# A change to a kernel

A Trainium2 kernel in raw Bass. Each change is traced through the code before it is run; then its result is given, and at the end why.

## The inputs

From the reference program:

~~~python
D_MODEL = 1024
BATCH = 1
SEQ = 512
DEPTH = 1
CHUNK = 64
Q_BLOCK = 128
HEAD_DIM = 64
N_HEADS_SB = 8
N_HEADS_FOX = 8
D_SB = N_HEADS_SB * HEAD_DIM
D_FOX = N_HEADS_FOX * HEAD_DIM
N_BRANCH = 2
IN_SIZES = (D_SB, D_SB, D_SB, D_SB,
            D_FOX, D_FOX, D_FOX, D_FOX,
            N_HEADS_FOX,
            N_BRANCH * D_MODEL)
D_IN = sum(IN_SIZES)
EPS = 1e-6
NEG_BIG = -1e30
QBLK = 128
MEM_LEN = 256
POOL_WIDTH = D_MODEL // 4
POOL_GROUPS = 4
POOL_GDIM = POOL_WIDTH // POOL_GROUPS
POOL_WINDOWS = (2, 4, 8, 16)
RWKV_WIDTH = D_MODEL // 4
RWKV_HEAD = 64
RWKV_HEADS = RWKV_WIDTH // RWKV_HEAD
D_DECAY_LORA = 64
D_AAA_LORA = 64
D_GATE_LORA = 128
RWKV_COLS = 3 * RWKV_WIDTH + D_DECAY_LORA + D_AAA_LORA + D_GATE_LORA
RWKV_SPLITS = tuple(int(i) for i in np.cumsum(
    [RWKV_WIDTH, RWKV_WIDTH, RWKV_WIDTH, D_DECAY_LORA, D_AAA_LORA]))
RWKV_GN_EPS = 64e-5
DIFF_WIDTH = D_MODEL // 2
DIFF_HEADS = 4
DIFF_VDIM = DIFF_WIDTH // DIFF_HEADS
XA_HEADS = 4
def setup_inputs(seed=0):
    out = dict(first_inputs(seed))
    for name, value in second_inputs(seed + 1).items():
        if name != "x":
            out[name + "_2"] = value
    return out
def setup_inputs(seed=0):
    import zlib
    import numpy as np
    out = dict(_drawn_inputs(seed))
    spreads = {}
    factors = {'norm_g': 5.339,
     'b_gate': 8.0,
     'mix_norm_g_2': 2.917,
     'pool_scale_2': 7.451,
     'rwkv_w2_2': 6.956,
     'rwkv_a0_2': 5.845,
     'rwkv_k_k_2': 6.152,
     'rwkv_k_a_2': 4.048,
     'rwkv_ln_w_2': 8.0,
     'rwkv_ln_b_2': 8.0,
     'diff_q_norm_2': 6.779,
     'diff_k_norm_2': 6.87,
     'diff_lk1_2': 4.647,
     'diff_lk2_2': 5.248,
     'diff_subln_2': 5.928,
     'xa_norm_g_2': 8.0,
     'mem_norm_g_2': 8.0,
     'xa_q_norm_2': 8.0,
     'xa_k_norm_2': 8.0,
     'ffn_norm_g_2': 12.575,
     'ffn_conv_b_2': 17.718}
    for name, (base, spread) in spreads.items():
        noise = np.random.default_rng([zlib.crc32(name.encode()), seed]).standard_normal(out[name].shape)
        drawn = base * np.exp(spread * noise) if base else spread * noise
        out[name] = __import__('jax').numpy.asarray(drawn.astype(out[name].dtype))
    for name, factor in factors.items():
        out[name] = (out[name] * factor).astype(out[name].dtype)
    return out
~~~

## The kernel

This version passes the check below. Parts that the changes do not touch are left out, as marked.

~~~python
from contextlib import ExitStack
import numpy as np
import concourse.bass as bass
from concourse import mybir
F32 = mybir.dt.float32
F32R = mybir.dt.float32r
BF16 = mybir.dt.bfloat16
ACT = mybir.ActivationFunctionType
ALU = mybir.AluOpType
P = 128
T = 512
D = 1024
KD = D // P
NB = T // P
HEAD = 64
HEADS = 8
FFN = 2816
KF = FFN // P
# ... lines 19 to 28 left out
CHUNK = 64
# ... lines 30 to 39 left out
HI = 2
# ... lines 41 to 48 left out
UP_PLAIN = 3
UP = 2 * (KF // 2 - UP_PLAIN)
STREAM = 63 + 2 * UP_PLAIN
DOWN_K = KF // 2
DOWN_N = T // 2
DOWN_PAIRS = KD // 2
DOWN_W = DOWN_K * P
A11, A12, A21, A22 = range(4)
S1, S2, S3, S4 = range(4)
FORMS = 7
P1, R5, P3, P6, R7, Q4, P2 = range(FORMS)
DOWN = FORMS * DOWN_PAIRS
DOWN_RAW, DOWN_HI = 5, 4
KH, TH = KD // 2, T // 2
UP_W = KH * P
UP_STEPS = [[(c, f) for c, fs in ((i, (P1, R5)), (i - 1, (Q4, P3)), (i, (R7, P6, P2))) if 0 <= c < UP for f in fs]
            for i in range(UP + 1)]
UP_STEPS[UP - 1] = [(c, f) for c, fs in ((UP - 1, (P1, R5, R7, P6)), (UP - 2, (Q4, P3)), (UP - 1, (P2,))) for f in fs]
UP_SEQ = [piece for step in UP_STEPS for piece in step]
UP_N = len(UP_SEQ)
UP_PAIRS = UP_N // 2
PAIR_RAW, PAIR_HI = 6, 4
# ... lines 71 to 76 stand in the diff
MADE = [key for m in range(2 * UP_PLAIN, KF) for key in [("gact", m)] + [("T1", k) for k in second_of_first(m)]] + \
    [(t, g) for t in ("T2", "T3", "T4") for g in range(4)]
GROUPS = ((0, 3), (3, 6), (6, 9), (9, 11))
PARAM_COLS = {}
_at = 0
for _n, _c in (("c", 8), ("b_ada", 24), ("norm_g", 8), ("b_gate", 16), ("final_g", 8), ("mix_g", 8),
               ("pool_scale", 2), ("mu", 8), ("w0", 2), ("a0", 2), ("k_k", 2), ("k_a", 2), ("r_k", 2),
               ("ln_w", 2), ("ln_b", 2), ("dq_g", 1), ("dk_g", 1), ("lq", 2), ("lk", 2), ("subln", 1),
               ("xa_g", 8), ("mem_g", 8), ("xq_g", 2), ("xk_g", 2), ("ffn_g", 8), ("conv_w", 66),
               ("conv_b", 22), ("b_forget", 1), ("lora", 256), ("g2", 256), ("pool_w", 256)):
# ... lines 87 to 140 left out
def build(nc, x_in, mem_in, params_in, consts_in, ada_in, stream_in, with_f_in, down_in, up_in, out, x2_kept, kx_kept, vx_kept, nF_kept, sums_kept, up_sums):
    with ExitStack() as ctx:
        sems = {}
        def sem(name):
            if name not in sems:
                sems[name] = ctx.enter_context(nc.semaphore(name))
            return sems[name]
        class Ring:
# ... lines 149 to 152 left out
            def use(self, banks):
                self.banks = banks
                self.turn = 0
# ... lines 156 to 166 left out
            def full(self, eng, key):
                eng.wait_ge(self.filled, self.ids[key][0] + 1)
                return bank[self.ids[key][1]]
            def out(self, key):
                return moved[self.ids[key][1]]
            def wait_out(self, eng, key):
                eng.wait_ge(moved[self.ids[key][1]], self.ids[key][2])
# ... lines 174 to 184 left out
            def full(self, eng, key):
                eng.wait_ge(self.filled, self.ids[key][0] + 1)
                return two_banks[self.ids[key][1]]
# ... lines 188 to 196 left out
        def sb_both(name, *dims):
            with nc.sbuf_tensor(name, [P, int(np.prod(dims))], F32) as plain:
# ... lines 199 to 206 left out
        xres = sb("xres", KD, T)
        h_raw, h_lo = sb_both("h", KD, T)
        h_high, h_hi = sb_both("h_high", KD, T)
        sums = sb("sums", 4, T)
        sq, acc, rms = sums[:, 0:2, :], sums[:, 2, :], sums[:, 3, :]
# ... lines 212 to 218 left out
        with nc.sbuf_tensor("arena", [P, ARENA], F32) as arena:
# ... lines 220 to 224 left out
        def at_r(name, a, *dims):
            n = int(np.prod(dims))
            assert a + n <= ARENA, (a, n)
            with ExitStack() as held:
                if a:
                    held.enter_context(nc.sbuf_tensor(name + "_below", [P, a], F32))
                part = held.enter_context(nc.sbuf_tensor(name, [P, n], F32R))
            return view(part[:, :], dims)
        def par(name, j=0, n=1):
            a = PARAM_COLS[name][0] + j
            return params[:, a:a + n]
# ... lines 236 to 246 left out
        def ones(n, rows=P):
# ... lines 248 to 255 left out
        qb, kb, vb = at(6144, 4, T), at(8192, 4, T), at(10240, 4, T)
# ... lines 257 to 318 left out
        first_raw, first_lo = at(KF * T, DOWN_K, DOWN_N), at_r("first_low", KF * T, DOWN_K, DOWN_N)
        SPARE = KF * T + 2 * quad
        second_lo = at_r("second_low", SPARE, DOWN_K, DOWN_N)
        t_hi = [at_r("t0_high", KF * T + quad, DOWN_K, DOWN_N), at_r("t1_high", SPARE + quad, DOWN_K, DOWN_N)]
# ... lines 323 to 325 left out
        q11, q12, q21, q22 = (quarter(gact_raw, i, n) for i in range(2) for n in range(2))
        l11, l12, l21, l22 = (quarter(gact_lo, i, n) for i in range(2) for n in range(2))
        form_raw = [q11, q11, q22, q11, q12, first_raw, q21]
        form_lo = [first_lo, second_lo, l22, l11, l12, first_lo, l21]
# ... lines 330 to 337 left out
        th_raw = [h11, ts_raw[0], h22, ts_raw[1], h12, ts_raw[2], h21]
        th_lo = [hl11, ts_lo[0], hl22, ts_lo[1], hl12, ts_lo[2], hl21]
        th_hi = [hh11, ts_hi[0], hh22, ts_hi[1], hh12, ts_hi[2], hh21]
        kept1, kept2, kept3 = ([sums[:, i, TH * p:TH * (p + 1)] for p in range(2)] for i in range(3))
        conv_in = at(SPARE + KH * TH * 6, 3, T + 2)
# ... lines 343 to 349 left out
        M = Ring("main", [0, 1, 2, 3])
# ... lines 351 to 362 left out
        chunk_end = []
# ... lines 364 to 395 left out
        UP_BANK = {P1: 0, P6: 0, R5: 1, P3: 1, R7: 2, Q4: 2, P2: 3}
        def up_bank_no(c, f):
            return 4 * (1 - c % 2) + UP_BANK[f]
        def up_bank(c, f):
            return bank[up_bank_no(c, f)][:, 0:TH]
        def up_tile(c, half):
# ... lines 402 to 410 stand in the diff
        def split_at(f, g):
            return g + 1 if f == 0 else DOWN_K + len(GROUPS) * (f - 1) + g + 1
        DOWN_SLOT = [1, 2, 0, 3, 4]
        DOWN_FREE = [104, 108, UP_N, UP_N, UP_N]
        DOWN_HI_SLOT = [1, 0, 2, 3]
        DOWN_HI_FREE = [108, UP_N, UP_N, UP_N]
        FROM_POOL = tuple(i for i in range(DOWN) if i % DOWN_PAIRS == 0)
# ... lines 418 to 425 left out
        def down_hi(i):
            s = DOWN_HI_SLOT[i % DOWN_HI]
            return slot_of(w_hi, s, DOWN_W) if s < HI else h_slots[2][s - HI][:, 0:DOWN_W]
# ... lines 429 to 458 left out
        def _(pe):
# ... lines 460 to 655 left out
            def side(i):
                tile, part = divmod(i, 2)
                key, m = ("vb", tile) if tile < 4 else ("zb", tile - 4) if tile < 8 else ("g", tile - 8)
# ... lines 659 to 797 left out
            def products(o, col, lhs, rhs, signal=None):
                for c in range(NB):
                    for hh, p in QUADS:
                        rows, tok = slice(HEAD * hh, HEAD * (hh + 1)), slice(P * c + CHUNK * p, P * c + CHUNK * (p + 1))
                        mm(o[hh][CHUNK * p:CHUNK * (p + 1), col + CHUNK * c:col + CHUNK * (c + 1)], lhs[rows, tok],
                           rhs[rows, tok], True, True, signal if (c, hh, p) == (NB - 1, 1, 0) else None)
            def squared(o, lhs, rhs, signal):
                for c in range(NB):
                    for hh, p in QUADS:
                        rows, col = slice(CHUNK * p, CHUNK * (p + 1)), 256 * hh + CHUNK * c
# ... lines 808 to 813 left out
            def crossed(o, col, parts, signal=None, first=lambda c: True, skip=False):
                for c in range(NB):
                    for n, (lhs, rhs) in enumerate(parts):
                        for hh, p in QUADS:
                            rows = slice(CHUNK * p, CHUNK * (p + 1))
# ... lines 819 to 821 left out
            def twisted(o, col, lhs, rhs, outward, signal=None):
                for c in range(NB):
                    for hh, p in ((0, 0), (0, 1), (1, 1 - outward), (1, outward)):
                        near, far = slice(CHUNK * p, CHUNK * (p + 1)), slice(CHUNK * (p ^ hh), CHUNK * ((p ^ hh) + 1))
                        rows, cols = (near, far) if outward else (far, near)
# ... lines 827 to 902 left out
            for c in range(1, NCH):
# ... lines 904 to 908 left out
                if c < NCH - 1:
                    o = C[1].take(pe, ("S", c))
                    for j in range(2):
                        for hh in range(2):
                            rows = slice(HEAD * hh, HEAD * (hh + 1))
# ... lines 914 to 917 left out
                for j in range(2):
                    for hh in range(2):
                        rows = slice(HEAD * hh, HEAD * (hh + 1))
# ... lines 921 to 928 left out
            def mixed_in(pair, first, last):
                if first == 0:
# ... lines 931 to 933 left out
                    pe.wait_ge(sem("weights_split"), PIECES * len(chunk_end))
                slot, hi, lo = mixed_banks[pair][0:3]
                for mi in range(2):
                    o, cols = mixed_banks[pair][3 + mi], slice(P * mi, P * (mi + 1))
                    for n in range(first, last):
                        k = MIX_ORDER[n]
                        if k in POOL_SPLITS:
                            pe.wait_ge(sem("heads_split"), POOL_SPLITS.index(k) + 1)
                        else:
                            pe.wait_ge(sem("mixers_split"), MIX_SPLITS.index(k) + 1)
# ... lines 944 to 1002 left out
                    project("xq", 1, KD, h, T, first=KD - 1)
                if i == 4:
                    head_sum(XA_HEADS - 1)
# ... lines 1006 to 1012 stand in the diff
                    for mi in range(2):
                        o = M.take(pe, ("up", 2 * j + mi, half))
                        for k in range(KD):
# ... lines 1016 to 1024 left out
                    chunk_end[-1] = ("up", 2 * j + 1, half)
            M.use([4, 5, 6, 7, 0, 1, 2, 3])
            for n, (c, f) in enumerate(UP_SEQ):
                if f == P6:
                    pe.wait_ge(sem("up_copied"), 2 * c + 1)
                elif f == Q4:
                    pe.wait_ge(sem("product_moved"), moved_at(c, SUM3))
                elif f == P3:
                    pe.wait_ge(sem("product_moved"), moved_at(c, C22))
                elif c < 2:
                    M.take(pe, ("up", c, f, "bank"))
                elif f == P1:
                    pe.wait_ge(sem("up_copied"), 2 * (c - 2) + 2)
                else:
                    pe.wait_ge(sem("product_moved"), moved_at(c - 2, {R5: C12, R7: C21, P2: C11}[f]))
                q = n // 2
                if q in PAIRS_POOL:
                    pe.wait_ge(sem("piece_low_pool"), 2 * PAIRS_POOL.index(q) + n % 2 + 1)
                elif n % 2 == 0:
                    pe.wait_ge(sem("piece_low"), PAIRS_DVE.index(q) + 1)
                if c == 0:
                    pe.wait_ge(sem("token_split"), T_ORDER.index(f) + 1)
                whi, wlo = (piece_of(v, n).rearrange("p (k n) -> p k n", k=KH) for v in (pair_hi, pair_lo))
                o = up_bank(c, f)
                for k in range(KH):
# ... lines 1050 to 1053 left out
                    mm(o, wlo[:, k, :], right[0], False, last, sem("product_done") if last else None, skip=True)
            for i in range(DOWN):
                f, p = down_form(i)
                if f in DOWN_BEFORE:
                    pe.wait_ge(sem("product_moved"), MOVED_UP + DOWN_PAIRS * DOWN_BEFORE[f] + p + 1)
                else:
                    pe.wait_ge(sem("product_moved"), moved_at(UP - 2 + f, C12))
                o = down_bank(i)
                whi, wlo = (v(i).rearrange("p (k n) -> p k n", k=DOWN_K) for v in (down_hi, down_lo))
                for k in range(DOWN_K):
# ... lines 1064 to 1066 left out
                    elif i in FROM_POOL and k % 3 == 0:
                        pe.wait_ge(sem("piece_low_pool"), 2 * len(PAIRS_POOL) + len(GROUPS) * FROM_POOL.index(i) + g + 1)
                    if p == 0 and f == 0:
                        pe.wait_ge(sem("forms_split"), split_at(f, k))
                    elif p == 0 and k % 3 == 0:
                        pe.wait_ge(sem("forms_split"), split_at(f, g))
# ... lines 1073 to 1076 left out
                    mm(o, wlo[:, k, :], right[0], False, last, sem("product_done") if last else None, skip=True)
            assert len(chunk_end) == STREAM
        @block.scalar
        def _(act):
            links = [0]
            def link(ins):
                links[0] += 1
                ins.then_inc(sem("act_link"), 1)
                act.wait_ge(sem("act_link"), links[0])
            chunks = [0]
            def full(key):
                return (F if key in F.ids else M).full(act, key)
# ... lines 1089 to 1113 left out
                    act.wait_ge(sem("product_done"), 2 * (q - PAIR_HI) + 2)
# ... lines 1115 to 1117 left out
                act.wait_ge(sem("product_done"), DOWN_HI_FREE[i] if i < DOWN_HI else UP_N + i - DOWN_HI + 1)
# ... lines 1119 to 1177 left out
            def first_high(first, last):
                for k in range(first, last):
                    act.wait_ge(sem("h_raw"), k + 1)
# ... lines 1181 to 1232 left out
            def silu(tag, m):
# ... lines 1234 to 1239 left out
                link(nc.scalar.activation(e, gated[tag][:, m, :], ACT.Exp, scale=-1.0))
# ... lines 1241 to 1253 left out
            for m in range(4):
                move(("qa", m), qa[:, m, :], scale=HEAD ** -0.5)
                split_after(m)
            for _ in range(2):
# ... lines 1258 to 1263 stand in the diff
            act.wait_ge(sem("keys_kept"), 32)
            for m in range(4):
                silu("a", m)
            for m in range(4):
# ... lines 1268 to 1273 left out
                .then_inc(M.out("f"), 1)
            M.wait_out(act, "f")
            link(nc.scalar.activation(fa, fx, ACT.Abs))
            link(nc.scalar.activation(fa, fa, ACT.Exp, scale=-1.0))
# ... lines 1278 to 1283 stand in the diff
                    c, half = divmod(m, 2)
                    move(("vb", m), vb[:, 2 * half:2 * half + 2, 256 * c:256 * (c + 1)],
                         lambda o: o.rearrange("p (b n) -> p b n", b=2), F)
                else:
                    move(("zb", m - 4), gated["b"][:, m - 4, :], None, F)
            def stick_step(i):
                if i % 2 == 0 and 2 <= i <= N:
                    side_out(i // 2 - 1)
                if i < N:
# ... lines 1293 to 1297 left out
                    link(nc.scalar.activation(e, o[:, :, 0:end], ACT.Abs))
                    link(nc.scalar.activation(e, e, ACT.Exp, scale=-1.0))
# ... lines 1300 to 1358 left out
            for i in range(2 * N + LAG):
                if i < N + 2:
                    stick_step(i)
                if i == N + 1:
                    act.wait_ge(sem("silu"), 8)
                    act.dma_start(nF_bc[1], nF_kept[2:4, :].partition_broadcast(P)).then_inc(sem("nF1_loaded"), 16)
                if i >= N:
# ... lines 1366 to 1371 stand in the diff
            for _ in range(2):
                split_weights()
            for m in range(KD):
                act.wait_ge(sem("merged_raw"), m + 1)
# ... lines 1376 to 1378 left out
            def between_blocks(k):
                act.wait_ge(sem("h_raw"), KD + k + 1)
                high(h_hi[:, k, :], h_raw[:, k, :], sem("h_hi"))
                split_after(k)
            squares(2, xres, T, lambda k: M.wait_out(act, ("wo", k)), between_blocks)
            act.dma_start(at(MIX_AT, DIFF_COL - MIX_COL), consts_in[:, MIX_COL:DIFF_COL]).then_inc(sem("mix_loaded"), 16)
# ... lines 1385 to 1390 stand in the diff
                for key, dst, bias, power in (("rw", decay[j], npar("w0", j), con("neg_half")),
                                              ("ra", avec[j], npar("a0", j), 0.0)):
                    o = M.full(act, (key, j))
                    nc.scalar.activation(dst, o, ACT.Exp, scale=-1.0, bias=bias).then_inc(M.out((key, j)), 1)
# ... lines 1395 to 1464 left out
            for i, nat in enumerate((vnat, knat, bnat, anat)):
                move(("nat", 0, i), nat[0], four)
            dq_inverse(7)
            for i, nat in enumerate((vnat, knat, bnat, anat)):
                move(("nat", 1, i), nat[1], four)
# ... lines 1470 to 1475 stand in the diff
            def dv_out(first, last):
                for i in range(first, last):
                    c, b = divmod(i, NB)
# ... lines 1479 to 1554 left out
            act.dma_start(xres, x2_kept).then_inc(sem("x2_back"), 16)
# ... lines 1556 to 1577 left out
            def before_queries(k):
                act.wait_ge(sem("h_raw"), 2 * KD + k + 1)
                high(h_hi[:, k, :], h_raw[:, k, :], sem("h_hi"))
                if k != 1:
                    split_after(k)
            squares(4, xres, T, lambda k: M.wait_out(act, ("wo2", k)), before_queries)
# ... lines 1584 to 1627 left out
            def before_ffn(k):
                act.wait_ge(sem("h_raw"), 3 * KD + k + 1)
                high(hf_hi[k], hf_raw[:, k, :], sem("h_hi"))
                split_after(k)
            squares(5, xres, T, lambda k: M.wait_out(act, ("xo", k)), before_ffn)
            inverse_rms(5, T)
            nc.scalar.preload_act_table_set("gelu_and_others")
            def gelu(m):
                act.wait_ge(sem("conv"), m + 1)
                nc.scalar.activation(gact_raw[:, m, :], gact_raw[:, m, :], ACT.Gelu).then_inc(sem("gelu"), 1)
            def first_high_of(m):
                if m < DOWN_K:
                    if m < 2 * UP_PLAIN:
                        M.wait_out(act, ("up", m, 1))
                    else:
# ... lines 1643 to 1649 stand in the diff
                act.wait_ge(sem("product_done"), up_at(c, f))
                if c >= 2:
                    act.wait_ge(sem("product_moved"), moved_at(c - 2, C11 if f == P1 else C12))
                to = kept1 if f == P1 else kept2
# ... lines 1654 to 1676 stand in the diff
                for c, f in step:
                    if n and UP_SEQ[n - 1][1] in (P1, P6):
                        keep(*UP_SEQ[n - 1])
                    if n % 2 == 0:
# ... lines 1681 to 1683 left out
                    if i == 0:
                        if f == P2:
                            for m in range(4, 6):
                                first_high_of(m)
                    elif i % 2 == 1:
                        if f == (R7 if i < UP - 1 else P2):
                            tap(up_tile(i - 1, 0))
                        if f == (P6 if i < UP - 1 else P2):
                            tap(up_tile(i - 1, 1))
                    else:
                        if f == (P1 if i < UP else Q4):
# ... lines 1695 to 1704 left out
            def form_high(f):
                act.wait_ge(sem("product_done"), UP_N + DOWN_PAIRS * (f - 1))
                for g, (first, last) in enumerate(GROUPS):
                    act.wait_ge(sem("forms_made"), {R5: made_at("T1", DOWN_K - 1), P6: made_at("T2", g), R7: made_at("T3", g),
                                                    Q4: made_at("T4", g)}.get(f, made_at("gact", KF - 1)))
                    high(t_hi[f % 2][:, first:last, :], form_raw[f][:, first:last, :], sem("forms_hi"))
# ... lines 1711 to 1718 left out
        def _(dve):
            links = [0]
            tt, ts, stt = nc.vector.tensor_tensor, nc.vector.tensor_scalar, nc.vector.scalar_tensor_tensor
            def link(ins):
                links[0] += 1
                ins.then_inc(sem("dve_link"), 1)
                dve.wait_ge(sem("dve_link"), links[0])
# ... lines 1726 to 1736 left out
            def low(lo, raw, hi, done):
                return tt(lo, raw, hi.bitcast(F32), ALU.subtract).then_inc(done, 1)
# ... lines 1739 to 1743 left out
            def low_h(n, k, lo, raw, hi):
                dve.wait_ge(sem("h_hi"), KD * n + k + 1)
                low(lo[:, k, :], raw[:, k, :], hi[:, k, :], sem("h_ready"))
            dve.wait_ge(sem("params_loaded"), 16)
            ts(nparams[:, :], params[:, 0:NCOLS], -1.0, None, ALU.mult).then_inc(sem("negated"), 1)
            tt(small[:, 0:2], par("lq", 0, 2), par("lk", 0, 2), ALU.mult).then_inc(sem("lam_products"), 1)
# ... lines 1750 to 1752 left out
            for k in range(KD):
                dve.wait_ge(sem("memory_hi"), k + 1)
                stt(memn_lo[:, k, :], mem_raw[:, k, :], par("mem_g", k), memn_hi[:, k, :].bitcast(F32),
                    ALU.mult, ALU.subtract).then_inc(sem("memory_ready"), 1)
            for k in range(KD):
                add_square(0, k, MEM)
            def keys_out(first, last):
                for m in range(first, last):
                    o = M.full(dve, ("kx", m))
                    tt(kx0[:, m, :], o[:, 0:MEM], rms[:, 0:MEM], ALU.mult).then_inc(M.out(("kx", m)), 1)
# ... lines 1763 to 1797 left out
                        .then_inc(sem("h_raw"), 1)
# ... lines 1799 to 1928 left out
                    ts(h_raw[:, m, :], xres[:, m, :], gmix[:, m:m + 1], None, ALU.mult).then_inc(sem("h_raw"), 1)
# ... lines 1930 to 1986 left out
            for j in range(2):
# ... lines 1988 to 1997 left out
                for part in range(2):
                    rows = slice(64 * part, 64 * part + 64)
# ... lines 2000 to 2120 left out
                    ins.then_inc(C[1].out(("S", c)) if j else sem("state0"), 1)
# ... lines 2122 to 2124 left out
            for j in range(2):
                o = MEANS.full(dve, ("ymean", j))
                tt(tA[j], tA[j], o, ALU.subtract).then_inc(MEANS.out(("ymean", j)), 1)
# ... lines 2128 to 2135 left out
            for n, k in enumerate(MIX_SPLITS):
                dve.wait_ge(sem("mixers_hi"), len(POOL_SPLITS) + n + 1)
                low(mix_lo[k], ycat03[:, k, :] if k < 4 else mix_raw[k - 4], mix_hi[k], sem("mixers_split"))
            dve.wait_ge(sem("x2_back"), 16)
            def queries_input(m):
                if m < KD:
                    M.wait_out(dve, ("wo2", m))
                    ts(h_raw[:, m, :], xres[:, m, :], par("xa_g", m), None, ALU.mult).then_inc(sem("h_raw"), 1)
# ... lines 2144 to 2156 left out
            def query_out(m):
# ... lines 2158 to 2160 left out
                tt(qx[:, m, :], o, rms[:, :], ALU.mult).then_inc(M.out(("xq", m)), 1)
# ... lines 2162 to 2167 left out
            def memory_weights(n):
                if 0 <= n < N:
# ... lines 2170 to 2172 left out
                    ts(w, w, small[:, 14 + n % 3:15 + n % 3], None, ALU.mult).then_inc(sem("xa_w"), 1)
            def memory_step(i):
# ... lines 2175 to 2185 left out
                for n in (i - 5, i - 6):
                    if 0 <= n < N and n % NB == NB - 1:
                        m = 2 * (n // NB) + i - 5 - n
                        dve.wait_ge(sem("xa_hi"), m + 1)
                        low(ox_lo[m // 4][:, m % 4, :], ox_raw[m // 4][:, m % 4, :], ox_hi[:, m, :], sem("xa_split"))
# ... lines 2191 to 2201 left out
            def ffn_input(m):
                if m < KD:
                    M.wait_out(dve, ("xo", m))
                    ts(hf_raw[:, m, :], xres[:, m, :], par("ffn_g", m), None, ALU.mult).then_inc(sem("h_raw"), 1)
                if m >= 1:
                    dve.wait_ge(sem("h_hi"), 3 * KD + m)
                    low(hf_lo[:, m - 1, :], hf_raw[:, m - 1, :], hf_hi[m - 1], sem("h_ready"))
# ... lines 2209 to 2225 stand in the diff
                dve.wait_ge(sem("gelu"), m + 1)
                link(tt(gact_raw[:, m, :], gact_raw[:, m, :], rms[:, :], ALU.mult))
                o = M.full(dve, ("up", m, 1))
                tt(gact_raw[:, m, :], o, gact_raw[:, m, :], ALU.mult).then_inc(M.out(("up", m, 1)), 1)
            def first_form(m):
                if m < DOWN_K:
                    dve.wait_ge(sem("forms_hi"), m + 1)
                    low(form_lo[0][:, m, :], q11[:, m, :], t_hi[0][:, m, :], sem("forms_split"))
                for k in second_of_first(m):
                    dve.wait_ge(sem("forms_split"), split_at(0, k))
                    tt(q11[:, k, :], q11[:, k, :], q12[:, k, :], ALU.subtract).then_inc(sem("forms_made"), 1)
            def low_pair(q):
                if q in PAIRS_DVE:
                    dve.wait_ge(sem("piece_hi"), q + 1)
                    low(pair_lo(q), pair_raw(q), pair_hi(q), sem("piece_low"))
            def to_tile(c, half, side):
                cols = slice(TH * side, TH * (side + 1))
                m = up_tile(c, half)
                return other[:, half, cols] if c % 2 else conv_in[:, m % 3, 2:T + 2][:, cols]
            def down_low(i):
# ... lines 2246 to 2268 stand in the diff
                    dve.wait_ge(sem("gelu"), m + 1)
                    if half == 0:
                        dve.wait_ge(sem("product_moved"), moved_at(c, C12))
# ... lines 2272 to 2281 stand in the diff
            dve.wait_ge(sem("token_made"), KD + 2)
            stt(ts_raw[1], h22, -1.0, ts_raw[0], ALU.mult, ALU.subtract).then_inc(sem("token_made"), 1)
            dve.wait_ge(sem("token_made"), KD + 3)
            tt(ts_raw[2], h21, ts_raw[1], ALU.add).then_inc(sem("token_made"), 1)
# ... lines 2286 to 2305 stand in the diff
            n = 0
            for i, step in enumerate(UP_STEPS):
                for c, f in step:
                    if n:
# ... lines 2310 to 2326 stand in the diff
            up_out(UP_N - 1)
            down_low(1)
            gact_out(UP - 1)
            def tile_of(p, half, first=0, last=T):
                return xres[:, 2 * p + half, first:last]
            def to_output(v, o, op):
                return tt(v, v, o, op)
            def down_out(i):
                f, p = down_form(i)
                dve.wait_ge(sem("product_done"), UP_N + i + 1)
                if f:
                    dve.wait_ge(sem("product_moved"), MOVED_UP + i - DOWN_PAIRS + 1)
# ... lines 2339 to 2343 left out
                if f == P6:
                    to_output(c12, o, ALU.add)
                    both = tile_of(p, 1).rearrange("q (a n) -> q a n", a=2)
                    ins = to_output(both, o.unsqueeze(1).broadcast_to([P, 2, DOWN_N]), ALU.subtract)
                else:
                    c, op = {P1: (c11, ALU.add), R5: (c22, ALU.subtract), P3: (c12, ALU.add), R7: (c22, ALU.add),
                             Q4: (c21, ALU.add), P2: (c11, ALU.add)}[f]
                    ins = to_output(c, o, op)
                ins.then_inc(sem("product_moved"), 1)
            for i in range(DOWN):
                f, g = down_form(i + DOWN_PAIRS)
                if i:
                    down_out(i - 1)
                if i == 0:
                    down_low(2)
                down_low(i + 3)
# ... lines 2360 to 2380 stand in the diff
            def low_weights(first, last):
                for c in range(first, last):
                    n = width_of(c) // PIECES
                    for i in range(PIECES):
                        cols = slice(n * i, n * (i + 1))
                        pool.wait_ge(sem("weights_hi"), PIECES * c + i + 1)
                        nc.gpsimd.tensor_tensor(lo_of(c)[:, cols], raw_of(c)[:, cols], hi_of(c)[:, cols].bitcast(F32),
# ... lines 2388 to 2397 stand in the diff
                    pool.dma_start(sums_kept[to, p], down_in[what, p], accum_op=ALU.add, max_dma_last_dim=4 * DOWN_W)\
                        .then_inc(sem("sums_added"), 16)
            def add_up(to, what, copied):
                pool.wait_ge(sem("sums_copied"), 16 * copied)
                for p in range(DOWN_PAIRS):
# ... lines 2403 to 2435 stand in the diff
            for j in range(2):
# ... lines 2437 to 2443 stand in the diff
                for j in range(2):
                    if lv == 1:
                        pool.wait_ge(sem(f"A_moved{j}"), 1)
# ... lines 2447 to 2449 left out
            for n, k in enumerate(POOL_SPLITS):
                if n == len(POOL_SPLITS) - 1:
                    low_weights(core, core + 1)
                pool.wait_ge(sem("mixers_hi"), n + 1)
# ... lines 2454 to 2460 stand in the diff
            ins.then_inc(sem("conv_zero"), 1)
            low_weights(up + HI, STREAM)
            for q in PAIRS_POOL:
                pool.wait_ge(sem("piece_hi"), q + 1)
                for n in (2 * q, 2 * q + 1):
                    nc.gpsimd.tensor_tensor(piece_of(pair_lo, n), piece_of(pair_raw, n), piece_of(pair_hi, n).bitcast(F32),
                                            ALU.subtract).then_inc(sem("piece_low_pool"), 1)
            for i in FROM_POOL:
                pool.wait_ge(sem("piece_hi"), UP_PAIRS + i + 1)
                for first, last in GROUPS:
                    cols = slice(P * first, P * last)
                    nc.gpsimd.tensor_tensor(down_lo(i)[:, cols], down_raw(i)[:, cols], down_hi(i)[:, cols].bitcast(F32),
                                            ALU.subtract).then_inc(sem("piece_low_pool"), 1)
        @block.sync
        def _(sp):
# ... lines 2476 to 2501 left out
            sp.dma_start(xres[:, :, :], x_in).then_inc(sem("x_loaded"), 16)
# ... lines 2503 to 2528 left out
            sp.wait_ge(sem("sums_added"), 8 * 16 * DOWN_PAIRS)
            for n, (c, f) in enumerate(UP_SEQ):
                q = n // 2
                if n % 2 == 0:
# ... lines 2533 to 2535 left out
                    else:
                        sp.wait_ge(sem("product_done"), 2 * (q - PAIR_RAW) + 2)
                sp.dma_start(piece_of(pair_raw, n), up_from[f][c]).then_inc(pair_loaded(q)[0], 16)
            down_from = [down_in[A11], sums_kept[S1], sums_kept[S4], sums_kept[S2], sums_kept[S3], down_in[A22], down_in[A12]]
            for i in range(DOWN):
                f, p = down_form(i)
                sp.wait_ge(sem("product_done"), DOWN_FREE[i] if i < DOWN_RAW else UP_N + i - DOWN_RAW + 1)
                sp.dma_start(down_raw(i), down_from[f][p]).then_inc(down_loaded(i)[0], 16)
            for f, half in ((Q4, 1), (P2, 0)):
                for p in range(DOWN_PAIRS):
                    m = 2 * p + half
                    sp.wait_ge(sem("product_moved"), MOVED_UP + DOWN_PAIRS * f + p + 1)
# ... lines 2548 to 2583 left out
def lay_stream(a):
    w_in, w_in2, up = (np.asarray(a[k])[0] for k in ("w_in", "w_in_2", "ffn_w_up_2"))
# ... lines 2586 to 2609 left out
def kernel(**inputs):
# ... lines 2611 to 2613 left out
    rows = lambda v: np.ascontiguousarray(v.T.reshape(KD, P, -1).transpose(1, 0, 2))
# ... lines 2615 to 2626 left out
    ins = [nc.dram_tensor("in_" + n, list(v.shape), F32, kind="ExternalInput").ap() for n, v in arrays.items()]
# ... lines 2628 to 2632 left out
    sums_kept = nc.dram_tensor("sums_kept", [4, DOWN_PAIRS, P, DOWN_W], F32, kind="Internal").ap()
    up_sums = nc.dram_tensor("up_sums", [4, UP, P, UP_W], F32, kind="Internal").ap()
# ... lines 2635 to 2638 left out
~~~

## The check

Each version is built for the chip and then run in the instruction-level simulator with its race detector on. The run must end, and the outputs must be finite and agree with the reference within bounds. A version can fail by a data race, a semaphore race, a deadlock, NaN or inf, wrong values, a read of memory that it has not written, or a refusal by the build. The simulator fills memory that was never written with NaN and refuses most reads of bytes that still belong to an earlier tile. The race detector takes semaphore waits and drains, with what follows from them, as order. Queue order serves between TensorE's matmuls and transposes, except in the row-tile case below; on another engine it does not order a compute instruction's write after an earlier compute instruction's read, whatever the distance. It also counts as data races, when nothing orders them, two engines on one PSUM bank and 32-partition quadrant, reads included; two matmuls from different row tiles of one tiling mode into one bank and quadrant; and two Pool instructions in which different Q7 cores both read or both write the same 16 partitions, the cores being counted from each operand's start partition. A wait on an engine's compute instruction covers its earlier compute instructions. Most reads of SBUF or PSUM bytes last written under another tensor's name are refused, padding included.

## Change 1, to the kernel above

~~~diff
--- before.py
+++ after.py
@@ -71,6 +71,7 @@
 PAIRS_POOL = [q for q in range(UP_PAIRS) if q % 7 in (2, 5)]
 PAIRS_DVE = [q for q in range(UP_PAIRS) if q % 7 not in (2, 5)]
 UP_MOVES = 5
+FIRST_AT = {2: (0, 1), 3: (2, 3), 4: (4, 5), 5: (6, 7), 6: (8, 9), 7: (10,)}
 T_ORDER = (P1, R5, R7, P6, P2, Q4, P3)
 def second_of_first(m):
     return range(2 * (m - DOWN_K), min(2 * (m - DOWN_K) + 2, DOWN_K)) if m >= DOWN_K else range(0)
@@ -402,9 +403,9 @@
             return 2 * (UP_PLAIN + c // 2) + half
         def up_at(c, f):
             return UP_SEQ.index((c, f)) + 1
-        C11, SUM3, C22, C21, C12 = range(1, UP_MOVES + 1)
+        C11, SUM3, C22, C21, C12 = range(UP_MOVES)
         def moved_at(c, which):
-            return UP_MOVES * c + which
+            return UP_MOVES * c + ((SUM3, C22, C11, C21, C12) if c == UP - 1 else range(UP_MOVES)).index(which) + 1
         MOVED_UP = UP_MOVES * UP
         def made_at(*key):
             return MADE.index(key) + 1
@@ -1006,7 +1007,7 @@
             project("xo", KD, KD, lambda k: (ox_hi[:, k, :], ox_lo[k // 4][:, k % 4, :]), T,
                     lambda k: pe.wait_ge(sem("xa_split"), k + 1))
             hf = lambda k: (hf_hi[k], hf_lo[:, k, :])
-            M.use([0, 1, 2, 3, 4, 5])
+            M.use([4, 5, 0, 1, 2, 3])
             for j in range(UP_PLAIN):
                 for half in range(2):
                     slot, w = next_chunk(KD, 256)
@@ -1258,6 +1259,8 @@
                 split_weights()
             act.wait_ge(sem("kx_ready"), 8)
             act.dma_start(kx_kept, kx0).then_inc(sem("keys_kept"), 16)
+            for to in (S1, S3):
+                act.dma_start(sums_kept[to], down_in[A21]).then_inc(sem("sums_copied"), 16)
             rows_out("va", va)
             o = TR.full(act, "gate")
             nc.scalar.activation(gate_rows, o, ACT.Copy).then_inc(TR.out("gate"), 1)
@@ -1278,6 +1281,8 @@
             nc.scalar.activation(fa, fa, ACT.Ln, bias=1.0).then_inc(sem("f_ln"), 1)
             for _ in range(2):
                 split_weights()
+            act.wait_ge(sem("sums_added"), 2 * 16 * DOWN_PAIRS)
+            act.dma_start(sums_kept[S2], sums_kept[S1]).then_inc(sem("sums_copied"), 16)
             N = PAIRS * NB
             def side_out(m):
                 if m < 4:
@@ -1366,6 +1371,10 @@
                     fox_step(i - N)
             for m in range(4):
                 gated_high(4 + m)
+            act.wait_ge(sem("sums_added"), 3 * 16 * DOWN_PAIRS)
+            act.dma_start(sums_kept[S4], sums_kept[S2]).then_inc(sem("sums_copied"), 16)
+            for to in (S1, S3):
+                act.dma_start(up_sums[to], up_in[A21]).then_inc(sem("sums_copied"), 16)
             for m in range(SIDE_G, 16):
                 gate_out(m)
                 gate_inverse(m)
@@ -1385,6 +1394,8 @@
             inverse_rms(2, T)
             squares(3, xres, T, lambda k: act.wait_ge(sem("x2_ready"), k + 1))
             act.dma_start(x2_kept, xres).then_inc(sem("x2_stored"), 16)
+            act.wait_ge(sem("sums_added"), 6 * 16 * DOWN_PAIRS)
+            act.dma_start(up_sums[S2], up_sums[S1]).then_inc(sem("sums_copied"), 16)
             split_weights()
             inverse_rms(3, T, rms2)
             def lora_rates(j):
@@ -1470,6 +1481,8 @@
             M.wait_out(act, ("bonus", 1))
             act.dma_start(dist, consts_in[:, DIFF_COL:].rearrange("p (a b) -> p a b", a=DIFF_HEADS))\
                 .then_inc(sem("dist_loaded"), 16)
+            act.wait_ge(sem("sums_added"), 7 * 16 * DOWN_PAIRS)
+            act.dma_start(up_sums[S4], up_sums[S2]).then_inc(sem("sums_copied"), 16)
             split_weights()
             PV.wait_out(act, "zcols")
             act.wait_ge(sem("decayed"), 8)
@@ -1643,7 +1656,10 @@
                         act.wait_ge(sem("forms_made"), made_at("gact", m))
                     high(t_hi[0][:, m, :], q11[:, m, :], sem("forms_hi"))
             def tap(m):
-                act.wait_ge(sem("product_moved"), moved_at(m - 2 * UP_PLAIN - m % 2, C12))
+                if m < 2 * UP_PLAIN:
+                    M.wait_out(act, ("up", m, 0))
+                else:
+                    act.wait_ge(sem("product_moved"), moved_at(m - 2 * UP_PLAIN - m % 2, C12))
                 nc.scalar.activation(gact_raw[:, m, :], conv_in[:, m % 3, 0:T], ACT.Identity, scale=par("conv_w", m),
                                      bias=par("conv_b", m)).then_inc(sem("taps"), 1)
             def keep(c, f):
@@ -1654,23 +1670,28 @@
                 nc.scalar.activation(to[c % 2], up_bank(c, f), ACT.Copy).then_inc(sem("up_copied"), 1)
             split_weights()
             for m in range(2):
+                tap(m)
+            for m in range(2):
                 gelu(m)
             split_weights()
             for i, f in enumerate(T_ORDER):
+                if i == 4:
+                    for m in range(2, 4):
+                        tap(m)
                 act.wait_ge(sem("token_made"), KD + 4)
                 high(th_hi[f], th_raw[f], sem("token_hi"))
             split_weights()
-            for m in range(2):
-                first_high_of(m)
             for m in range(2, 4):
                 gelu(m)
             split_weights()
-            for m in range(2, 4):
+            for m in range(4):
                 first_high_of(m)
             for m in range(4, 6):
-                gelu(m)
+                tap(m)
             pair_high(0)
             pair_high(1)
+            for m in range(4, 6):
+                gelu(m)
             pair_high(2)
             n = 0
             for i, step in enumerate(UP_STEPS):
@@ -2209,17 +2230,14 @@
             residual("xo", 5, ffn_input)
             dve.wait_ge(sem("conv_zero"), 1)
             dve.wait_ge(sem("rms_ready"), 6)
-            def conv(m, plain):
+            def to_conv(m):
+                if m >= 3:
+                    dve.wait_ge(sem("conv"), m - 2)
+                o = M.full(dve, ("up", m, 0))
+                tt(conv_in[:, m % 3, 2:T + 2], o, rms[:, :], ALU.mult).then_inc(M.out(("up", m, 0)), 1)
+            def conv(m):
                 a, c = conv_in[:, m % 3, :], gact_raw[:, m, :]
-                if plain:
-                    if m >= 3:
-                        dve.wait_ge(sem("conv"), m - 2)
-                    o = M.full(dve, ("up", m, 0))
-                    tt(a[:, 2:T + 2], o, rms[:, :], ALU.mult).then_inc(M.out(("up", m, 0)), 1)
-                    M.wait_out(dve, ("up", m, 0))
-                    link(ts(c, a[:, 0:T], par("conv_w", m), par("conv_b", m), ALU.mult, ALU.add))
-                else:
-                    dve.wait_ge(sem("taps"), m - 2 * UP_PLAIN + 1)
+                dve.wait_ge(sem("taps"), m + 1)
                 link(stt(c, a[:, 1:T + 1], par("conv_w", KF + m), c, ALU.mult, ALU.add))
                 stt(c, a[:, 2:T + 2], par("conv_w", 2 * KF + m), c, ALU.mult, ALU.add).then_inc(sem("conv"), 1)
             def gact_plain(m):
@@ -2246,23 +2264,29 @@
                 if i < DOWN and i not in FROM_POOL:
                     dve.wait_ge(sem("piece_hi"), UP_PAIRS + i + 1)
                     low(down_lo(i), down_raw(i), down_hi(i), sem("piece_low"))
+            def second_outputs(c):
+                k2, k3 = kept2[c % 2], kept3[c % 2]
+                dve.wait_ge(sem("up_copied"), 2 * c + 2)
+                tt(k3, up_bank(c, R7), k2, ALU.subtract).then_inc(sem("product_moved"), 1)
+                dve.wait_ge(sem("product_moved"), moved_at(c, SUM3))
+                tt(to_tile(c, 1, 1), k3, up_bank(c, R5), ALU.subtract).then_inc(sem("product_moved"), 1)
             def up_out(n):
                 c, f = UP_SEQ[n]
                 if f not in (P2, Q4, P3):
                     return
                 dve.wait_ge(sem("product_done"), n + 1)
                 moved_ = lambda ins: ins.then_inc(sem("product_moved"), 1)
-                k1, k2, k3 = kept1[c % 2], kept2[c % 2], kept3[c % 2]
+                k1, k2 = kept1[c % 2], kept2[c % 2]
                 if f == P2:
                     moved_(tt(to_tile(c, 0, 0), up_bank(c, P2), k1, ALU.add))
-                    dve.wait_ge(sem("up_copied"), 2 * c + 2)
-                    moved_(tt(k3, up_bank(c, R7), k2, ALU.subtract))
-                    dve.wait_ge(sem("product_moved"), moved_at(c, SUM3))
-                    moved_(tt(to_tile(c, 1, 1), k3, up_bank(c, R5), ALU.subtract))
+                    if c < UP - 1:
+                        second_outputs(c)
                 elif f == Q4:
                     moved_(tt(to_tile(c, 1, 0), up_bank(c, Q4), k2, ALU.subtract))
                 else:
                     moved_(tt(to_tile(c, 0, 1), up_bank(c, P3), k2, ALU.add))
+                    if c == UP - 2:
+                        second_outputs(UP - 1)
             def gact_out(c):
                 for half in range(2):
                     m = up_tile(c, half)
@@ -2272,10 +2296,21 @@
                     tt(gact_raw[:, m, :], gact_raw[:, m, :], other[:, half, :], ALU.mult).then_inc(sem("forms_made"), 1)
                     if m >= DOWN_K:
                         first_form(m)
-            for m in range(2):
-                conv(m, True)
-            for k in range(KD):
-                stt(h_raw[:, k, :], xres[:, k, :], par("ffn_g", k), rms[:, :], ALU.mult, ALU.mult).then_inc(sem("token_made"), 1)
+            def normed(first, last):
+                for k in range(first, last):
+                    stt(h_raw[:, k, :], xres[:, k, :], par("ffn_g", k), rms[:, :], ALU.mult, ALU.mult)\
+                        .then_inc(sem("token_made"), 1)
+            def low_tokens(i):
+                f = T_ORDER[i]
+                dve.wait_ge(sem("token_hi"), i + 1)
+                low(th_lo[f], th_raw[f], th_hi[f], sem("token_split"))
+            to_conv(0)
+            normed(0, 1)
+            conv(0)
+            to_conv(1)
+            normed(1, 2)
+            conv(1)
+            normed(2, KD)
             dve.wait_ge(sem("token_made"), KD)
             tt(ts_raw[0], h11, h12, ALU.subtract).then_inc(sem("token_made"), 1)
             tt(h12, h12, h22, ALU.subtract).then_inc(sem("token_made"), 1)
@@ -2286,20 +2321,23 @@
             for m in range(2):
                 gact_plain(m)
             for m in range(2, 4):
-                conv(m, True)
-            for i, f in enumerate(T_ORDER):
-                dve.wait_ge(sem("token_hi"), i + 1)
-                low(th_lo[f], th_raw[f], th_hi[f], sem("token_split"))
+                to_conv(m)
+            for i in range(3):
+                low_tokens(i)
+            for m in range(2, 4):
+                conv(m)
+            for i in range(3, 5):
+                low_tokens(i)
             for m in range(2, 4):
                 gact_plain(m)
-            for m in range(2):
-                first_form(m)
             for m in range(4, 6):
-                conv(m, True)
-            for m in range(2, 4):
-                first_form(m)
+                to_conv(m)
             low_pair(0)
+            for m in range(4, 6):
+                conv(m)
             low_pair(1)
+            for i in range(5, FORMS):
+                low_tokens(i)
             for m in range(4, 6):
                 gact_plain(m)
             low_pair(2)
@@ -2310,17 +2348,15 @@
                         up_out(n - 1)
                     if n % 2 == 1:
                         low_pair((n + 5) // 2)
+                    if f == R5:
+                        for m in FIRST_AT.get(i, ()):
+                            first_form(m)
                     if i % 2 == 1:
-                        if f == R5:
-                            for m in range(2):
-                                m = 2 * UP_PLAIN - 2 + m if i == 1 else up_tile(i - 3, m)
-                                if m < DOWN_K:
-                                    first_form(m)
                         if f == (P6 if i < UP - 1 else P2):
-                            conv(up_tile(i - 1, 0), False)
+                            conv(up_tile(i - 1, 0))
                     elif i:
                         if f == (R5 if i < UP else Q4):
-                            conv(up_tile(i - 2, 1), False)
+                            conv(up_tile(i - 2, 1))
                         if f == P6:
                             gact_out(i - 1)
                     n += 1
@@ -2360,21 +2396,21 @@
                 if f < FORMS:
                     first, last = GROUPS[g]
                     rows = lambda v: v[:, first:last, :]
-                    if f == P3:
-                        dve.wait_ge(sem("forms_made"), made_at("T2", 3))
-                        tt(rows(q12), rows(q12), rows(q22), ALU.subtract).then_inc(sem("forms_made"), 1)
-                    if f == P6:
-                        dve.wait_ge(sem("product_done"), UP_N + DOWN_PAIRS)
-                        tt(rows(first_raw), rows(q21), rows(q11), ALU.add).then_inc(sem("forms_made"), 1)
                     if f == Q4:
                         dve.wait_ge(sem("forms_made"), made_at("T4", g))
                     if f == R7:
                         dve.wait_ge(sem("forms_made"), made_at("T3", g))
                     dve.wait_ge(sem("forms_hi"), split_at(f, g))
                     low(rows(form_lo[f]), rows(form_raw[f]), rows(t_hi[f % 2]), sem("forms_split"))
-                    if f == R5:
+                    if f == P3:
                         dve.wait_ge(sem("forms_made"), made_at("T1", DOWN_K - 1))
                         stt(rows(q11), rows(q22), -1.0, rows(q11), ALU.mult, ALU.subtract).then_inc(sem("forms_made"), 1)
+                    if f == P6:
+                        dve.wait_ge(sem("forms_made"), made_at("T2", 3))
+                        tt(rows(q12), rows(q12), rows(q22), ALU.subtract).then_inc(sem("forms_made"), 1)
+                    if f == R7:
+                        dve.wait_ge(sem("product_done"), UP_N + DOWN_PAIRS)
+                        tt(rows(first_raw), rows(q21), rows(q11), ALU.add).then_inc(sem("forms_made"), 1)
             down_out(DOWN - 1)
         @block.gpsimd
         def _(pool):
@@ -2388,10 +2424,6 @@
                                                 ALU.subtract).then_inc(sem("weights_split"), 1)
             nc.gpsimd.memset(small[:, 63:64], 0.0).then_inc(sem("fills"), 1)
             mixers = chunk_end.index(("zr", 1))
-            def copy(to, what, added=0):
-                if added:
-                    pool.wait_ge(sem("sums_added"), 16 * DOWN_PAIRS * added)
-                pool.dma_start(to, what).then_inc(sem("sums_copied"), 16)
             def add_down(to, what, copied):
                 pool.wait_ge(sem("sums_copied"), 16 * copied)
                 for p in range(DOWN_PAIRS):
@@ -2403,33 +2435,20 @@
                     chunks = slice(UP // 4 * p, UP // 4 * (p + 1))
                     pool.dma_start(up_sums[to, chunks], up_in[what, chunks], accum_op=ALU.add, max_dma_last_dim=8192)\
                         .then_inc(sem("sums_added"), 16)
-            low_weights(0, 12)
-            copy(sums_kept[S1], down_in[A21])
-            copy(sums_kept[S3], down_in[A21])
-            low_weights(12, 15)
+            vb, go = chunk_end.index(("vb", 1)), chunk_end.index(("oa", 3)) + 3
+            low_weights(0, vb - 4)
             add_down(S1, A22, 2)
+            low_weights(vb - 4, vb - 2)
             add_down(S3, A11, 2)
-            low_weights(15, 18)
-            copy(sums_kept[S2], sums_kept[S1], 2)
-            copy(up_sums[S1], up_in[A21])
-            low_weights(18, 20)
-            copy(up_sums[S3], up_in[A21])
-            low_weights(20, 22)
-            add_down(S2, A11, 5)
-            add_up(S1, A22, 5)
-            low_weights(22, 24)
-            add_up(S3, A11, 5)
-            low_weights(24, 26)
-            copy(sums_kept[S4], sums_kept[S2], 5)
-            copy(up_sums[S2], up_sums[S1], 5)
-            low_weights(26, 28)
-            add_down(S4, A12, 7)
-            add_up(S2, A11, 7)
-            low_weights(28, 33)
-            copy(up_sums[S4], up_sums[S2], 7)
-            low_weights(33, 36)
-            add_up(S4, A12, 8)
-            low_weights(36, mixers + HI)
+            low_weights(vb - 2, vb + 3)
+            add_down(S2, A11, 3)
+            low_weights(vb + 3, go + 2)
+            add_down(S4, A12, 6)
+            low_weights(go + 2, go + 3)
+            add_up(S1, A22, 6)
+            low_weights(go + 3, go + 4)
+            add_up(S3, A11, 6)
+            low_weights(go + 4, mixers + HI)
             pool.wait_ge(sem("x2_ready"), 1)
             for s in range(3):
                 nc.gpsimd.memset(zraw[:, s, 0:1], 0.0)
@@ -2437,7 +2456,9 @@
                 ins = nc.gpsimd.memset(pool_u[:, j, 0:PAD], 0.0)
             ins.then_inc(sem("pads_zero"), 1)
             core = chunk_end.index(("dq", 7)) + 4
-            low_weights(mixers + HI, core)
+            low_weights(mixers + HI, core - 6)
+            add_up(S2, A11, 7)
+            low_weights(core - 6, core)
             pool.wait_ge(sem("mix_loaded"), 16)
             lower = con("lower", 5, CHUNK)
             for lv in range(1, 6):
@@ -2454,7 +2475,9 @@
                 nc.gpsimd.tensor_tensor(mix_lo[k], ycat03[:, k, :] if k < 4 else mix_raw[k - 4], mix_hi[k].bitcast(F32),
                                         ALU.subtract).then_inc(sem("heads_split"), 1)
             up = chunk_end.index(("up", 1, 0))
-            low_weights(core + 1, up + HI)
+            low_weights(core + 1, core + 4)
+            add_up(S4, A12, 8)
+            low_weights(core + 4, up + HI)
             pool.wait_ge(sem("h_raw"), 3 * KD + 1)
             for s in range(3):
                 ins = nc.gpsimd.memset(conv_in[:, s, 0:2], 0.0)
~~~

### Trace

1. The hunks, in order:
 - `FIRST_AT` maps an up step to the tiles of `first_form`.
 - `moved_at` becomes a lookup, with another order for c == UP-1.
 - The plain up ring uses banks `[4, 5, 0, 1, 2, 3]`.
 - Scalar takes over the DRAM copies to `sums_kept` and `up_sums` (`sums_copied`, `sums_added`).
 - `tap` serves plain tiles too, and Scalar's up prologue is reordered.
 - `conv` splits into `to_conv` and `conv`. `second_outputs` is factored out, and `low_tokens` and `first_form` move.
 - In the down loop, T2, T3 and T4 each move one form later, behind that form's `low`.
 - Pool's `copy` goes, and the adds are re-spaced.

2. `moved_at`: for c < UP-1 the order is C11, SUM3, C22, C21, C12, numbered 1 to 5 as before. For c = 15, `UP_STEPS[15]` runs P1, R5, R7, P6, then Q4 and P3 of c = 14, then P2 of 15. `up_out` at P3 of 14 issues C12 of 14 (75), then `second_outputs(15)` issues SUM3 (76) and C22 (77). P2 gives C11 (78), then Q4 gives 79 and P3 gives 80. The tuple `(SUM3, C22, C11, C21, C12)` says the same. R7 and R5 of 15 stand before P3 of 14 in the sequence, so the wait on that P3 covers both. The counts agree.

3. Ring: twelve takes over six banks. Tiles (0,0),(1,0) take 4,5; (0,1),(1,1) take 0,1; (2,0),(3,0) take 2,3; (2,1),(3,1) take 4,5; (4,0),(5,0) take 0,1; (4,1),(5,1) take 2,3. The sequence then takes 4,5,6,7 for c = 0 and 0 to 3 for c = 1, matching `4 * (1 - c % 2) + UP_BANK[f]`. Does the first take of 4 or 5 respect its earlier user? `take` is left out, so this stays open but gives no failure.

4. DRAM sums, with 4 adds of 16 per call. Two copies give 32, and `add_down(S1, A22, 2)` waits 32. S1 and S3 end at `sums_added` 128, where Scalar waits before S2 <- S1 (48). `add_down(S2, A11, 3)` waits 48 and ends at 192. Scalar then issues S4, up S1 and up S3 (96). Three adds wait 96 and end at 384. The S2 copy gives 112, its add 448; the S4 copy gives 128, its add 512. Sync waits 8*64 = 512. Could a wait be met by other increments? Each later copy or add is gated by the previous total, so no increment beyond the awaited count is in flight. The copies are same-dtype DRAM to DRAM, legal from Scalar's queue. Whether Pool's `low_weights(0, vb - 2)` precedes Scalar's wait depends on chunk counts that are left out.

5. Up prologue: Vector runs `to_conv(0)`, `normed(0, 1)`, then `conv(0)` waiting `taps` 1. Scalar's `tap(0)` waits the out of (0,0), which `to_conv(0)` raised. `conv(2)` waits `taps` 3, which Scalar raises at T_ORDER index 4 after `token_hi` 4; Vector needs only `token_hi` 3 before it. `conv(4)` waits `taps` 5; `tap(4)` follows `first_high_of(3)`, which waits the out of (3,1), from `gact_plain(3)` earlier on Vector. `gelu(4)` follows `pair_high(1)` and needs `conv` 5, which follows `low_pair(0)` only. Four `split_weights` remain. No cycle appears. `conv_in[:, m % 3]` is rewritten at m >= 3 after `conv` m-2, so the old reader has ended.

6. `FIRST_AT`: tiles 0 to 10 keep their order at steps 2 to 7, none earlier than before, so `forms_hi` suffices. `second_of_first(11)` at step 6 waits `split_at(0, 1)` = 2, while 10 are already issued. This closes.

7. Down loop. `MADE` needs T2 0..3, T3, T4; P3, P6 and R7 emit them in that order. What do they read? For f == P3, `low(rows(form_lo[f]), rows(form_raw[f]), ...)` has `form_lo[P3] = l22` and `form_raw[P3] = q22`. Then `stt(rows(q11), rows(q22), -1.0, rows(q11), ...)` reads q22. Is l22 the same memory as q22? `gact_lo`'s declaration is left out. The printed evidence points to one place: `h_raw, h_lo = sb_both(...)` and `first_raw, first_lo = at(KF * T, ...), at_r("first_low", KF * T, ...)` pair raw and low at one address, and P1 and R5, whose q11 is needed later, get separate low buffers. In the earlier order every raw quarter had its last use before its own low: T3 read q22 ahead of P3's low, T4 read q11 ahead of P6's.

8. With that aliasing, the first trip is i = 4, f = P3, g = 0. Vector writes l22 rows 0 to 3 with an increment of `forms_split`, then waits only `forms_made` for T1, long since met, and issues the T2 instruction reading those bytes as q22. No wait on `forms_split` lies between. The Trainium skill's VectorE page says its drain does not make a same-engine read after write safe. The read is unordered with the write. Behind it lie residue instead of raw values in T2, bytes last written under the low tensor's name, and the same destruction for T3 (q22) and T4 (q11, after P6's low into l11).

9. Correction to the strength of step 8: it rests on the unprinted address of `gact_lo`. If that were a separate 11264-word buffer, T2 would read intact raw data and the move would be harmless. At about 45 KB per partition beside gact, that is unlikely in a layout that reuses `first_raw` for `first_lo`.

10. Weighing: sums, rings and prologue close on their counts. The down-loop move is met on every schedule at P3, first as an unordered read after write on Vector. A refused foreign-name read and wrong values are the next candidates from the same line. The forecast is a data race.

Verdict before the run: it fails with a data race (chance of passing: 22 in 100).

### Result

The version failed with a data race.

~~~text
RaceCondition: Single-core race (core 0)
READ(arena) without proper synchronization with prior op WRITE(gact_low) which is DVE instruction #1086, but this READ is only synchronized with DVE instructions through #1074.
Prior Instruction I-13287 : DVE TensorTensor wait:S[forms_hi]>=16 out=[dt.float32r@gact_low_set+5888:[[11264, 128], [512, 3], [1, 256]]] in=[dt.float32@arena_set+5888:[[24800, 128], [512, 3], [1, 256]], dt.float32@t0_high_set:[[2816, 128], [1, 768]]] op=AluOpType.subtract  update:S[forms_split]++1
Current Instruction I-13289 : DVE TensorScalarPtr wait:S[forms_made]>=22 out=[dt.float32@arena_set:[[24800, 128], [512, 3], [1, 256]]] in=[dt.float32@arena_set+5888:[[24800, 128], [512, 3], [1, 256]], -1, dt.float32@arena_set:[[24800, 128], [512, 3], [1, 256]]] op0=AluOpType.mult reverse0=False op1=AluOpType.subtract reverse1=False apply_transpose=False is_tensor_scalar_addr=False is_scalar_tensor_tensor=True is_tensor_tensor_scan=False negate_second_output=False  update:S[forms_made]++1
~~~

## Trying a fix

Steps 7 and 8 found it. I-13287, #1086, is P3's `low` into `gact_low` at +5888; I-13289 is T2, reading `arena` at +5888 as `q22`, ordered only through #1074. T2 and T3 must precede P3's low, T4 must precede P6's: all three late placements are faults.

~~~diff
--- before.py
+++ after.py
@@ -2397,4 +2397,10 @@
                     first, last = GROUPS[g]
                     rows = lambda v: v[:, first:last, :]
+                    if f == P3:
+                        dve.wait_ge(sem("forms_made"), made_at("T2", 3))
+                        tt(rows(q12), rows(q12), rows(q22), ALU.subtract).then_inc(sem("forms_made"), 1)
+                    if f == P6:
+                        dve.wait_ge(sem("product_done"), UP_N + DOWN_PAIRS)
+                        tt(rows(first_raw), rows(q21), rows(q11), ALU.add).then_inc(sem("forms_made"), 1)
                     if f == Q4:
                         dve.wait_ge(sem("forms_made"), made_at("T4", g))
@@ -2403,13 +2409,7 @@
                     dve.wait_ge(sem("forms_hi"), split_at(f, g))
                     low(rows(form_lo[f]), rows(form_raw[f]), rows(t_hi[f % 2]), sem("forms_split"))
-                    if f == P3:
+                    if f == R5:
                         dve.wait_ge(sem("forms_made"), made_at("T1", DOWN_K - 1))
                         stt(rows(q11), rows(q22), -1.0, rows(q11), ALU.mult, ALU.subtract).then_inc(sem("forms_made"), 1)
-                    if f == P6:
-                        dve.wait_ge(sem("forms_made"), made_at("T2", 3))
-                        tt(rows(q12), rows(q12), rows(q22), ALU.subtract).then_inc(sem("forms_made"), 1)
-                    if f == R7:
-                        dve.wait_ge(sem("product_done"), UP_N + DOWN_PAIRS)
-                        tt(rows(first_raw), rows(q21), rows(q11), ALU.add).then_inc(sem("forms_made"), 1)
             down_out(DOWN - 1)
         @block.gpsimd
~~~

T2 runs in R5's pass, T3 ahead of P3's low and T4 ahead of P6's, so every raw quarter is read before its low replaces it, and `forms_made` still counts T2, T3, T4 in the order of `MADE`. This order passed before the change. The DRAM sums, `moved_at`, rings, taps and `FIRST_AT` stay changed; a second fault among them, in the down phase or in the final values, is the remaining risk, and a small one since their counts close. Chance of passing: 87 in 100.

The patched version passed the check.

The run confirms the order of T2, T3 and T4 against the lows. It took back the three moves together; only T2's late placement was reported by a run, and the patched version was not run on a chip. The patch cures the fault. It gives up the whole down-loop move and keeps the rest of the change. T2 could also stand ahead of P3's low, if `MADE` and T3's wait were reordered; that was not run.

## Why change 1 failed

The deciding rule comes from the message, which wants the read synchronized with the earlier write. The Trainium skill's VectorE page agrees that its drain does not make a same-engine read after write safe. Before the change the T2 `stt` stood under `if f == R5`, whose low goes to `second_lo`, so q22 was still raw. A mere wait would have ordered the read but left T2 reading residue.

A chip is harmed wherever the read sees the landed low, which has replaced raw values that T2 needs; only a stale read would still give T2 the raw values.

The trace in hindsight. The forecast was right, and steps 7 and 8 decided it. Step 8 has one false count: "writes l22 rows 0 to 3"; group `(0, 3)` holds three rows, 0 to 2, as `[512, 3]` shows. Steps 7 to 9 rested on the left-out declaration behind `gact_lo`; the message settles it, since `gact_low` overlaps arena there. The later damage that step 8 names, T3 reading q22 and T4 reading q11, was not run alone; the patched version lacks it, with T3 and T4 ahead of the lows of P3 and P6. The message leaves open the `take` of step 3 and the chunk counts of step 4; the patched version keeps both parts of the change and passes.

To carry over. When a step that reads a raw operand is moved past a split whose low half is stored over that operand, check the address of each low buffer against every later raw read. A wait on the split's semaphore orders such a read, but it does not bring the raw values back, so the read has to come before the low.
